# A change to a kernel

A Trainium2 kernel in raw Bass. Each change is traced through the code before it is run; then its result is given, and at the end why.

## The inputs

From the reference program:

~~~python
D_MODEL = 1024
BATCH = 1
SEQ = 1024
DEPTH = 2
HEAD_DIM = 64
Q_HEADS = 8
KV_HEADS = 2
GROUP = Q_HEADS // KV_HEADS
ATTN_WIDTH = Q_HEADS * HEAD_DIM
KV_WIDTH = KV_HEADS * HEAD_DIM
WINDOW = 128
BLOCK = 128
POOL_WIDTH = D_MODEL - ATTN_WIDTH
POOL_WINDOWS = (2, 4, 8, 16)
POOL_GROUPS = len(POOL_WINDOWS)
POOL_GC = POOL_WIDTH // POOL_GROUPS
EVEN_IN = ATTN_WIDTH + 2 * KV_WIDTH + ATTN_WIDTH + POOL_WIDTH + POOL_WIDTH
EVEN_MIX = ATTN_WIDTH + POOL_WIDTH
CONV_WIDTH = D_MODEL
CONV_K = 31
ODD_IN = 3 * CONV_WIDTH
EPS = 1e-6
NEG = -1e30
N_EVEN = (DEPTH + 1) // 2
N_ODD = DEPTH // 2
DEPTH_2 = 1
N_META = 16
D_MIX = D_MODEL
D_ATTN = D_MIX // 2
N_ATTN_HEADS = D_ATTN // HEAD_DIM
D_CONV = D_MIX - D_ATTN
N_CONV_GROUPS = D_CONV // HEAD_DIM
CONV_WIDTH_2 = 3
D_FF = 4 * D_MODEL
Q_BLOCK = 128
EPS_2 = 1e-5
NEG_INF = -1e30
D_IN_PROJ = 3 * D_ATTN + N_ATTN_HEADS + 3 * D_CONV
_drawn_inputs = setup_inputs
def setup_inputs(seed=0):
    out = dict(first_inputs(seed))
    for name, value in second_inputs(seed + 1).items():
        if name != "x":
            out[name + "_2"] = value
    return out
def setup_inputs(seed=0):
    import zlib
    import numpy as np
    out = dict(_drawn_inputs(seed))
    spreads = {}
    factors = {'a_sinks': 3.003,
     'c_ln_b': 3.596,
     'norm_mix_g_2': 3.249,
     'out_norm_g_2': 40.784,
     'norm_mlp_g_2': 12.432,
     'final_norm_g_2': 19.163}
    for name, (base, spread) in spreads.items():
        noise = np.random.default_rng([zlib.crc32(name.encode()), seed]).standard_normal(out[name].shape)
        drawn = base * np.exp(spread * noise) if base else spread * noise
        out[name] = __import__('jax').numpy.asarray(drawn.astype(out[name].dtype))
    for name, factor in factors.items():
        out[name] = (out[name] * factor).astype(out[name].dtype)
    return out
~~~

## The kernel

This version passes the check below. Parts that the changes do not touch are left out, as marked.

~~~python
from contextlib import ExitStack
import concourse.bass as bass
from concourse import mybir
ALU = mybir.AluOpType
ACT = mybir.ActivationFunctionType
AX = mybir.AxisListType
F32 = mybir.dt.float32
F32R = mybir.dt.float32r
BF16 = mybir.dt.bfloat16
I32 = mybir.dt.int32
P = 128
S = 1024
D = 1024
KD = D // P
NB = S // P
HALF = 512
# ... lines 17 to 22 left out
MA = (META + HALF) // 2
# ... lines 24 to 122 left out
def pieces(lo, hi):
    while lo < hi:
        end = min(hi, (lo // HALF + 1) * HALF)
        yield lo, end
        lo = end
def build(nc, x, meta, weights, gains, taps, pool_w, pool_scale, conv_w, b_f, sinks, final_g, out):
    with ExitStack() as ctx:
# ... lines 130 to 150 left out
        o_rb = top[0] + 4 * META
        RBM = fixed("RBM", [P, L])
        RB = RBM[:, META:]
        IDENT = fixed("IDENT", [P, P])
        GROUPS = fixed("GROUPS", [P, P])
        IDENTB = fixed("IDENTB", [P, P], BF16)
        MASKB = fixed("MASKB", [P, P], BF16)
        COLSEL = fixed("COLSEL", [P, 15])
        ROWSEL = fixed("ROWSEL", [8, 8, P])
        GAINS = fixed("GAINS", [P, NGAIN, KD])
        PSCALE = fixed("PSCALE", [P, 4])
        CONVW = fixed("CONVW", [P, 4, 3])
        BF = fixed("BF", [8, 1])
        SINKS = fixed("SINKS", [P, HEADS])
        EPS = fixed("EPS", [P, 2])
        o_dist = top[0]
        DIST = fixed("DIST", [P, 2 * P])
        INVC = fixed("INVC", [P, 16])
        o_rt = top[0]
        RT = fixed("RT", [8, P])
        RR = fixed("RR", [8, P])
        SMALL = fixed("SMALL", [P, 96])
        area = top[0]
        assert area + 75904 <= nc.sbuf_usable_end, (area, nc.sbuf_usable_end)
        XTOK = at("XTOK", [P, NB, D], area)
        SQ = at("SQ", [P, 2, S], area + 61440)
        SSUM = at("SSUM", [P, S], area + 61440 + 8192)
        P0 = at("P0", [P, 18, S], area)
        PW = at("PW", [P, 4, P], area + 73728)
        VT0 = at("VT0", [P, NB, P], o_x)
        BIAS = at("BIAS", [P, HEADS, 2 * P], o_x + 4096)
        YT0 = at("YT0", [P, 2, GROUP * HD], o_x + 12288)
        SS0 = at("SS0", [P, 2, GROUP, 2 * P], o_x + 14336)
        PT0 = at("PT0", [P, 2 * GROUP, P], o_x + 22528)
        PAD = [at(f"PAD{n}", [P, 16 + S], o_x + 14336 + 4160 * n) for n in range(2)]
        XD0 = nc.dram_tensor("x_kept0", (P, KD, S), F32, kind="Internal").ap()
        G1 = at("G1", [P, KD, TAPS - 1 + S], area)
        YG = at("YG", [P, KD, S], area + 33728)
        SQH = at("SQH", [P, 2, 2, HALF], area + 66496)
        SSUMH = (RBM[:, 0:HALF], RBM[:, HALF:S])
        RTH = (RT, RR)
        TAPW = at("TAPW", [P, KD, TAPS], area + 74688)
        ONES = at("ONES", [P, P], o_dist)
        XMT = G1[0:META, 1, TAPS - 1:]
        K2 = at("K2", [P, 4, L], area + 16896)
        KL2 = at("KL2", [P, 4, L], area + 16896, F32R)
        CU = G1[:, 0:4, 0:L]
        Q2 = at("Q2", [P, 4, S], area + 33536)
        QL2 = at("QL2", [P, 4, S], area + 33536, F32R)
        VF = [at(f"VF{n}", [P, L], area + 49920 + 4160 * n) for n in range(2)]
        T2 = [at(f"T2_{n}", [P, L], area + 49920 + 4160 * n) for n in range(2)]
        CUMH = at("CUMH", [8, L], area + 58240, F32R)
        CUML = at("CUML", [8, L], area + 54080, F32R)
        KH2 = at("KH2", [P, L], o_x + 27648, F32R)
        QH2 = at("QH2", [P, S], area + 49920, F32R)
        MXH = at("MXH", [8, P], o_rt, F32R)
        MXL = at("MXL", [8, P], o_rt + 512, F32R)
        o_m = (area + 58240, o_xh + 25600)
        KE = [[at(f"KE{r}{e}", [P, LP], o_m[r] + 4608 * e, F32R) for e in range(2)] for r in range(2)]
        QE = [[at(f"QE{r}{e}", [P, S], o_m[r] + 9216 + 4096 * e, F32R) for e in range(2)] for r in range(2)]
        o_s = (o_xh, o_xh + 12800)
        KK = [at(f"KK{e}", [P, LP], o_s[e], F32R) for e in range(2)]
        QQ = [at(f"QQ{e}", [P, S], o_s[e] + 4608, F32R) for e in range(2)]
        QM = [at(f"QM{e}", [P, S], o_s[e] + 8704, F32R) for e in range(2)]
        VX = at("VX", [P, NB + 1, 4, 3 * HD], o_x)
        SQ2 = [at(f"SQ2_{n}", [P, HALF], o_xh + 43008 + 2048 * n) for n in range(2)]
        PT2 = [at(f"PT2_{n}", [P, HALF], o) for n, o in enumerate((o_xh + 47104, o_rb, o_rb + 2048))]
        HN = at("HN", [P, 2, HD], o_dist + 512)
        YH = at("YH", [P, 4, L], area + 16896, F32R)
        YL = at("YL", [P, 4, S], area + 33536, F32R)
        CVH = at("CVH", [P, 4, S], o_xh + 49152, F32R)
        CVL = at("CVL", [P, 4, TAPS - 1 + S], area, F32R)[:, :, 0:L]
        XD = nc.dram_tensor("x_kept", (P, KD, S), F32, kind="Internal").ap()
        CUMD = nc.dram_tensor("cum_rows", (HEADS, 2, L), F32, kind="Internal").ap()
        AH = at("AH", [P, 2, FG, S], area, F32R)
        AL = at("AL", [P, 2, FG, S], area + 32768, F32R)
        TM = at("TM", [P, 2, S], area + 65536)
        GFIN = at("GFIN", [P, D], o_xh)
        OT = at("OT", [P, 4, D], o_xh + 4096)
        OSQ = at("OSQ", [P, D], o_xh + 20480)
        PS = ctx.enter_context(nc.psum_tensor("PS", [P, 8 * HALF], F32))
        def slot(n):
            return PS[:, (n % 2) * S:(n % 2 + 1) * S]
        def out_slot(b):
            return PS[:, (b % 4) * S:(b % 4 + 1) * S]
        def bank(b, n=1):
            return PS[:, b * HALF:(b + n) * HALF]
        def sem(name):
            return ctx.enter_context(nc.semaphore(name))
        x_in = [sem(f"x_in{b}") for b in range(NB)]
        small_in = sem("small_in")
        taps_in = sem("taps_in")
        meta_in = sem("meta_in")
        gfin_in = sem("gfin_in")
        w_in = [sem(f"w_in{u}") for u in range(NW)]
        w_hi = [sem(f"w_hi{u}") for u in range(NW)]
        w_ready = sem("w_ready")
        consts = sem("consts")
        psum_full = sem("psum_full")
        evacuated = sem("evacuated")
        x_hi = sem("x_hi")
        x_split = sem("x_split")
        squared = sem("squared")
        sq_added = sem("sq_added")
        n_sum = sem("n_sum")
        n_root = sem("n_root")
        n_inv = sem("n_inv")
        n_wide = sem("n_wide")
        n_rb = sem("n_rb")
        step = Signal(sem("vector_step"))
        astep = Signal(sem("scalar_step"))
        gate_done = sem("gate_done")
        pooled = sem("pooled")
        pool_out = sem("pool_out")
        pool_taken = sem("pool_taken")
        v0_turned = sem("v0_turned")
        v0_ready = sem("v0_ready")
        s0_ready = sem("s0_ready")
        s0_max = sem("s0_max")
        p0_ready = sem("p0_ready")
        pt0_ready = sem("pt0_ready")
        pt0_copied = sem("pt0_copied")
        o0_ready = sem("o0_ready")
        yt0_ready = sem("yt0_ready")
        ya_turned = sem("ya_turned")
        ya_ready = sem("ya_ready")
        half_full = sem("half_full")
        bank_free = [sem(f"bank_free{n}") for n in range(4)]
        h_squared = [sem("squared_a"), sem("squared_b")]
        h_added = [sem("sq_added_a"), sem("sq_added_b")]
        h_sum = [sem("n_sum_a"), sem("n_sum_b")]
        h_root = [sem("n_root_a"), sem("n_root_b")]
        h_inv = [sem("n_inv_a"), sem("n_inv_b")]
        h_wide = [sem("n_wide_a"), sem("n_wide_b")]
        h_new = [sem("x_new_a"), sem("x_new_b")]
        h_scaled = [sem("x_scaled_a"), sem("x_scaled_b")]
        cf_ready = [sem("cf_ready_a"), sem("cf_ready_b")]
        cf_mid = [sem("cf_mid_a"), sem("cf_mid_b")]
        cn_ready = [sem("cn_ready_a"), sem("cn_ready_b")]
        cn_silu = [sem("cn_silu_a"), sem("cn_silu_b")]
        y1_ready = [sem("y1_ready_a"), sem("y1_ready_b")]
        mu_sum = sem("mu_sum")
        tap_product = sem("tap_product")
        tap_added = sem("tap_added")
        diag_ready = sem("diag_ready")
        taps_run = sem("taps_run")
        group_ready = sem("group_ready")
        m_scaled = sem("m_scaled")
        m_turned = sem("m_turned")
        m_root = sem("m_root")
        m_hi = sem("m_hi")
        m_split = sem("m_split")
        f_log = sem("f_log")
        y2_ready = sem("y2_ready")
        y2_hi = sem("y2_hi")
        y2_split = sem("y2_split")
        cv_hi = sem("cv_hi")
        cv_split = sem("cv_split")
        sem_init = sem("attention_init")
        x0_kept = sem("x0_kept")
        x0_back = sem("x0_back")
        x_kept = sem("x_kept")
        x_back = sem("x_back")
        z_ready = sem("z_ready")
        cum_hi = sem("cum_hi")
        cum_lo = sem("cum_lo")
# ... lines 317 to 354 left out
        UNITS0 = 2 * NB
# ... lines 356 to 359 left out
        def unit2(n):
# ... lines 361 to 363 left out
            for j in UNITS2[half][i]:
                q0 = max(half * HALF, P * j - META)
                w = (half + 1) * HALF - q0
# ... lines 367 to 390 left out
        def tokens(h):
            return slice(h * HALF, (h + 1) * HALF)
        def conv_out(h):
            return slice(0, HALF) if h == 0 else slice(TAPS - 1 + HALF, TAPS - 1 + S)
# ... lines 395 to 420 left out
        def _(sp):
# ... lines 422 to 475 left out
            for p in range(P_IN2B + 6):
# ... lines 477 to 482 left out
                if 0 <= k < KD:
                    if k == 0:
                        sp.wait_ge(x0_kept, 16 * 4)
                        sp.wait_ge(ya_ready, UNITS0)
# ... lines 487 to 634 left out
        def _(pe):
            full = Signal(psum_full)
            def transposes_in():
                pe.wait_ge(consts, 2)
                for b in range(NB):
# ... lines 640 to 642 left out
                    for k in range(KD):
                        last = nc.tensor.transpose(slot(b)[:, k * P:(k + 1) * P], XTOK[:, b, k * P:(k + 1) * P], IDENT[:])
                    full.by(last)
            def three(dst, wh, wl, xh, xl, first, last, cols=None):
                for n, (w, v) in enumerate(((wh, xh), (wh, xl), (wl, xh))):
                    for a, b in cols or ((0, HALF), (HALF, S)):
# ... lines 649 to 651 left out
            def chunk(p, x_ready, meta=False, hooks=None):
# ... lines 653 to 656 left out
                for k in range(KD):
# ... lines 658 to 661 left out
                    if meta:
                        three(bank(4 + c % 2)[:, 0:MA], *w, XHM[:, k, 0:MA], XLM[:, k, 0:MA], k == 0, k == KD - 1,
                              ((0, MA),))
                        m = three(slot(use), *w, XH[:, k, :], XL[:, k, :], k == 0, k == KD - 1,
                                  ((MA - META, HALF), (HALF, S)))
                    else:
                        m = three(slot(use), *w, XH[:, k, :], XL[:, k, :], k == 0, k == KD - 1)
                m.then_inc(psum_full, 1)
            def half_job(p, job, x_ready=None, hooks=()):
                n, h = JOB[job], job[2]
                u = p % NW
                pe.wait_ge(w_ready, p + 1)
                if n >= 4:
                    wait_freed(pe, JOBS[n - 4])
                for k in range(KD):
                    for at_k, hook in hooks:
                        if at_k == k:
                            hook()
                    if x_ready is not None:
                        pe.wait_ge(x_split, x_ready + k + 1)
                    m = three(ring(job), WH[:, u, k * P:(k + 1) * P], WL[:, u, k * P:(k + 1) * P],
                              XH[:, k, tokens(h)], XL[:, k, tokens(h)], k == 0, k == KD - 1, ((0, HALF),))
                m.then_inc(half_full, 1)
            def front_job(p, job, before, x_ready=None, hooks=()):
                u = p % NW
                pe.wait_ge(w_ready, p + 1)
                wait_freed(pe, JOBS[JOB[job] - 4])
                if before is not None:
                    wait_freed(pe, before)
                parts = ((ring(job)[:, 0:LA], 0, LA), (beyond(job[1]), LA, LA + LB))
                for k in range(KD):
                    for at_k, hook in hooks:
                        if at_k == k:
                            hook()
                    if x_ready is not None:
                        pe.wait_ge(x_split, x_ready + k + 1)
                    for dst, a, b in parts:
                        m = three(dst, WH[:, u, k * P:(k + 1) * P], WL[:, u, k * P:(k + 1) * P],
                                  XHM[:, k, a:b], XLM[:, k, a:b], k == 0, k == KD - 1, ((0, b - a),))
                m.then_inc(half_full, 1)
            def key_job(p, job, before, hooks=()):
                u = p % NW
                pe.wait_ge(w_ready, p + 1)
                wait_freed(pe, JOBS[JOB[job] - 4])
                for dst, a, b in ((ring(job)[:, 0:LA], 0, LA), (beyond(job[1]), LA, LA + LB)):
                    if a == LA:
                        wait_freed(pe, before)
                    for k in range(KD):
                        for at_k, hook in hooks:
                            if at_k == k and a == 0:
                                hook()
                        m = three(dst, WH[:, u, k * P:(k + 1) * P], WL[:, u, k * P:(k + 1) * P],
                                  XHM[:, k, a:b], XLM[:, k, a:b], k == 0, k == KD - 1, ((0, b - a),))
                m.then_inc(half_full, 1)
            def norm_sum(n):
                pe.wait_ge(consts, 7)
                pe.wait_ge(sq_added, (KD - 1) * (n + 1))
                for b in range(NB):
                    m = nc.tensor.matmul(bank(6)[0:8, 0:P], COLSEL[:, 7 - b:15 - b], SSUM[:, b * P:(b + 1) * P],
                                         start=b == 0, stop=b == NB - 1, skip_group_check=True)
                m.then_inc(n_sum, 1)
            def norm_wide(n):
                pe.wait_ge(n_inv, n + 1)
                for b in range(NB):
                    m = nc.tensor.matmul(bank(6, 2)[:, b * P:(b + 1) * P], ROWSEL[:, b, :], RR[:],
                                         start=True, stop=True, skip_group_check=True)
                m.then_inc(n_wide, 1)
            def half_sum(h, e):
                pe.wait_ge(h_added[h], (KD - 1) * (e + 1))
                for b in range(4):
                    m = nc.tensor.matmul(bank(4 + h)[0:8, 0:P], COLSEL[:, 7 - b:15 - b], SSUMH[h][:, b * P:(b + 1) * P],
                                         start=b == 0, stop=b == 3, skip_group_check=True)
                m.then_inc(h_sum[h], 1)
            def half_wide(h, e):
                pe.wait_ge(h_inv[h], e + 1)
                for b in range(4):
                    m = nc.tensor.matmul(bank(4 + h)[:, b * P:(b + 1) * P], ROWSEL[:, b, :], RTH[h][:],
                                         start=True, stop=True, skip_group_check=True)
                m.then_inc(h_wide[h], 1)
            def block0():
                pe.wait_ge(evacuated, USE0 + V0 + 1)
                for b in range(NB):
                    m = nc.tensor.transpose(bank(6, 2)[:, b * P:(b + 1) * P], P0[:, V0, b * P:(b + 1) * P], IDENT[:])
                m.then_inc(v0_turned, 1)
                pe.wait_ge(evacuated, USE0 + 14)
                pe.wait_ge(small_in, 16 * 6)
                pe.wait_ge(pooled, 4)
                pe.wait_ge(v0_ready, 1)
                def pool_mix(g):
                    if g == 0:
                        pe.wait_ge(evacuated, USE0 + 18)
                    elif g == 1:
                        pe.wait_ge(s0_max, UNITS0)
                    else:
                        pe.wait_ge(pool_taken, g - 1)
                    for h in range(2):
                        m = nc.tensor.matmul(slot(g + 1)[:, h * HALF:(h + 1) * HALF], PW[:, g, :],
                                             P0[:, U0 + g, h * HALF:(h + 1) * HALF], start=True, stop=True)
                    m.then_inc(pool_out, 1)
                def gate_steps(n, ks):
                    p = 14 + n
                    u = p % NW
                    for k in ks:
                        if k == 0:
                            pe.wait_ge(w_ready, p + 1)
                            pe.wait_ge(evacuated, USE0 + p)
                        m = three(slot(1), WH[:, u, k * P:(k + 1) * P], WL[:, u, k * P:(k + 1) * P], XH[:, k, :], XL[:, k, :],
                                  k == 0, k == KD - 1)
                        if k == KD - 1:
                            m.then_inc(psum_full, 1)
                def beside(t, part):
                    n = 2 + 2 * t + part
                    if n < 4 * KD:
                        gate_steps(n // KD, (n % KD,))
                    else:
                        pool_mix(n - 4 * KD)
                def scores(t):
                    n, half = divmod(t, 2)
                    r = half * HD
                    if t >= 1:
                        pe.wait_ge(s0_max, t)
                    k0 = P if n == 0 else 0
                    for j in range(GROUP):
                        m = nc.tensor.matmul(slot(0)[:, j * 2 * P + k0:(j + 1) * 2 * P],
                                             P0[r:r + HD, Q0 + j, n * P:(n + 1) * P],
                                             P0[r:r + HD, K0, (n - 1) * P + k0:(n + 1) * P],
                                             start=True, stop=True)
                    m.then_inc(s0_ready, 1)
                def keys_down(t):
                    pe.wait_ge(p0_ready, t + 1)
                    if t >= 1:
                        pe.wait_ge(pt0_copied, t)
                    first = 1 if t < 2 else 0
                    for j in range(GROUP):
                        for h in range(first, 2):
                            m = nc.tensor.transpose(bank(4, 2)[:, (2 * j + h) * P:(2 * j + h + 1) * P],
                                                    SS0[:, t % 2, j, h * P:(h + 1) * P], IDENT[:])
                    m.then_inc(pt0_ready, 1)
                def values(t):
                    n, half = divmod(t, 2)
                    first = 1 if n == 0 else 0
                    pe.wait_ge(pt0_copied, t + 1)
                    if t >= 1:
                        pe.wait_ge(yt0_ready, t)
                    for j in range(GROUP):
                        for h in range(first, 2):
                            m = nc.tensor.matmul(bank(6)[:, j * HD:(j + 1) * HD], PT0[:, 2 * j + h, :],
                                                 VT0[:, n - 1 + h, half * HD:(half + 1) * HD],
                                                 start=h == first, stop=h == 1)
                    m.then_inc(o0_ready, 1)
                def turn(t):
                    pe.wait_ge(yt0_ready, t + 1)
                    if t >= 1:
                        pe.wait_ge(ya_ready, t)
                    for m_ in range(2):
                        m = nc.tensor.transpose(bank(7)[:, m_ * P:(m_ + 1) * P], YT0[:, t % 2, m_ * P:(m_ + 1) * P],
                                                IDENT[:])
                    m.then_inc(ya_turned, 1)
                scores(0)
                gate_steps(0, (0, 1))
                for t in range(UNITS0):
                    if t + 1 < UNITS0:
                        scores(t + 1)
                    beside(t, 0)
                    keys_down(t)
                    beside(t, 1)
                    values(t)
                    if t >= 1:
                        turn(t - 1)
                turn(UNITS0 - 1)
                pool_mix(2)
                pool_mix(3)
            def mean1(h, first, end):
                for i in range(first, end):
                    c = ((0, 1, 2, 3, 4, 5, 6, 7), (0, 1, 2, 3, 4, 5, 6, 7))[h][i]
                    if c == ADD_GROUP:
                        pe.wait_ge(tap_added, (TAPS - 1) * (h + 1))
                    elif (c, h) in TAP_GROUPS:
                        pe.wait_ge(group_ready, TAP_GROUPS.index((c, h)) + 1)
                    else:
# ... lines 842 to 846 left out
            def run_taps(b):
# ... lines 848 to 855 left out
                for i in range(TAP_BATCH[part], TAP_BATCH[part + 1]):
                    j = taps_of(h)[i]
                    m = nc.tensor.matmul(bank(6), diagonal(b, i - TAP_BATCH[part]),
                                         G1[:, c, h * HALF + j:(h + 1) * HALF + j], start=i == 0, stop=i == TAPS - 1,
# ... lines 860 to 989 left out
            def values(n):
# ... lines 991 to 999 left out
                for j, q0, a, w in tiles:
                    keys = min(P, L - P * j)
                    m = nc.tensor.matmul(o[:, q0 - half * HALF:q0 - half * HALF + w],
# ... lines 1003 to 1030 left out
            def heads_conv(c):
# ... lines 1032 to 1036 left out
                for h in range(2):
                    m = nc.tensor.matmul(bank(6 + h), GROUPS[:], Q2[:, c, h * HALF:(h + 1) * HALF],
                                         start=True, stop=True)
                m.then_inc(yc_sum, 1)
            def out2(n, ks):
# ... lines 1042 to 1047 left out
                for k in ks:
# ... lines 1049 to 1054 left out
                    m = three(slot(use), WH[:, u, k * P:(k + 1) * P], WL[:, u, k * P:(k + 1) * P], xh, xl,
# ... lines 1056 to 1058 left out
            def mlp():
                def first_kind(c, use, g):
                    for j in range(FG):
# ... lines 1062 to 1068 left out
                        for k in range(KD):
                            pe.wait_ge(x_split, X_MLP + k + 1)
                            m = three(slot(uu), WH[:, cc % NW, k * P:(k + 1) * P], WL[:, cc % NW, k * P:(k + 1) * P],
                                      XH[:, k, :], XL[:, k, :], k == 0, k == KD - 1)
                        m.then_inc(psum_full, 1)
                def second_kind(c, use, g):
                    gp = g % 2
                    for j in range(FG):
                        cc = c + j
                        pe.wait_ge(w_ready, cc + 1)
                        for e in range(2):
                            uu = use + 2 * j + e
                            pe.wait_ge(evacuated, uu - 1)
                            for k in range(FG):
                                pe.wait_ge(a_split, FG * g + k + 1)
                                w0 = (e * FG + k) * P
                                m = three(slot(uu), WH[:, cc % NW, w0:w0 + P], WL[:, cc % NW, w0:w0 + P],
# ... lines 1086 to 1150 left out
        def _(act):
            for t, src in ((GAINS, gains), (PSCALE, pool_scale), (CONVW, conv_w), (BF, b_f),
                           (SINKS, sinks), (PW, pool_w)):
# ... lines 1154 to 1201 left out
            for t in range(UNITS0):
# ... lines 1203 to 1210 left out
                ins.then_inc(pt0_copied, 1)
                if t + 1 < UNITS0:
# ... lines 1213 to 1217 left out
            for h in range(2):
                for k in range(KD):
                    if h == 0 and k == 0:
                        act.wait_ge(ya_ready, UNITS0)
# ... lines 1222 to 1224 left out
                    if h == 0 and k >= 4:
                        act.wait_ge(pool_taken, k - 3)
# ... lines 1227 to 1241 left out
            def tap_products(p):
                while made[0] < 2 * TAPS:
# ... lines 1244 to 1247 left out
                    tap, col = TAPW[:, ADD_GROUP, j:j + 1], G1[:, ADD_GROUP, h * HALF + j:(h + 1) * HALF + j]
# ... lines 1249 to 1260 left out
            def sigmoid_b(h, i):
                job = (N_B, GLU_ORDER[i], h)
                wait_full(act, job)
                freed_by(nc.scalar.activation(G1[:, GLU_ORDER[i], TAPS - 1 + h * HALF:TAPS - 1 + (h + 1) * HALF], ring(job),
# ... lines 1265 to 1538 left out
        def _(dve):
# ... lines 1540 to 1544 left out
                                       op0=ALU.mult, op1=ALU.subtract).then_inc(x_split, 1)
            def half_lo(h, x_ready, k, src):
                dve.wait_ge(x_hi, x_ready[h] + k + 1)
                v.tensor_tensor(XL[:, k, tokens(h)], src, XH[:, k, tokens(h)].bitcast(F32),
                                ALU.subtract).then_inc(x_split, 1)
            def half_add(h, e, k):
                dve.wait_ge(h_squared[h], KD * e + k + 1)
                if k >= 2:
                    dve.wait_ge(h_added[h], (KD - 1) * e + k - 1)
                so_far = bank(SQ_BANK[h, e])
                v.tensor_tensor(so_far if k < KD - 1 else SSUMH[h], so_far, SQH[:, h, k % 2, :],
                                ALU.add).then_inc(h_added[h], 1)
            def half_inverse(h, e):
                dve.wait_ge(h_root[h], e + 1)
                v.reciprocal(RTH[h][:], RTH[h][:]).then_inc(h_inv[h], 1)
            def add_square(n, k, sq=SQ, ssum=SSUM):
                if k == 0:
                    return
                dve.wait_ge(squared, KD * n + k + 1)
                if k >= 2:
                    dve.wait_ge(sq_added, (KD - 1) * n + k - 1)
                v.tensor_tensor(ssum[:], sq[:, 0, :] if k == 1 else ssum[:], sq[:, k % 2, :],
                                ALU.add).then_inc(sq_added, 1)
            def norm(n):
                dve.wait_ge(n_root, n + 1)
                v.reciprocal(RR[:], RT[:]).then_inc(n_inv, 1)
                dve.wait_ge(n_wide, n + 1)
                v.tensor_copy(RB[:], bank(6, 2)).then_inc(n_rb, 1)
                dve.wait_ge(n_rb, n + 1)
            def take(c, dst):
                use = USE[c]
                dve.wait_ge(psum_full, use + 1)
                v.tensor_copy(dst, slot(use)).then_inc(evacuated, 1)
                dve.wait_ge(evacuated, use + 1)
            for b in range(NB):
                dve.wait_ge(psum_full, b + 1)
                v.tensor_copy(X[:, :, b * P:(b + 1) * P], slot(b).rearrange("p (k t) -> p k t", k=KD)).then_inc(evacuated, 1)
            dve.wait_ge(evacuated, NB)
            for k in range(KD):
                lo(X_IN0, k, X[:, k, :], G_PRE0)
            for k in range(KD):
                add_square(N_PRE0, k)
            norm(N_PRE0)
            with dve.Fori(0, U0 // 2 + 2) as i:
                for u in range(2):
                    use = USE0 + u
                    dve.wait_ge(psum_full, i * 2 + (use + 1))
                    v.tensor_tensor(P0[:, i * 2 + u, :], slot(use), RB[:], ALU.mult).then_inc(evacuated, 1)
            dve.wait_ge(x0_kept, 16 * 4)
            then(v.memset(PAD[0][:, 0:16], 0.0))
            then(v.memset(PAD[1][:, 0:16], 0.0))
            def windows(g):
                u = P0[:, U0 + g, :]
                then(v.tensor_copy(PAD[0][:, 16:], u))
                a = 0
                for lvl in range(g + 1):
                    sh = 1 << lvl
                    then(v.tensor_tensor(PAD[1 - a][:, 16:], PAD[a][:, 16:], PAD[a][:, 16 - sh:16 + S - sh], ALU.add))
                    a = 1 - a
                w = WINDOWS[g]
                then(v.tensor_tensor(PAD[a][:, 16:16 + w], PAD[a][:, 16:16 + w], INVC[:, 0:w], ALU.mult))
                then(v.tensor_tensor(P0[:, U0 + g, 0:w], PAD[a][:, 16:16 + w], P0[:, U0 + g, 0:w], ALU.subtract))
                v.scalar_tensor_tensor(out=P0[:, U0 + g, w:], in0=PAD[a][:, 16 + w:], scalar=1.0 / w,
                                       in1=P0[:, U0 + g, w:], op0=ALU.mult, op1=ALU.subtract).then_inc(pooled, 1)
                dve.wait_ge(pooled, g + 1)
            dve.wait_ge(evacuated, USE0 + 10)
            dve.wait_ge(consts, 34)
            for c in range(4):
                windows(c)
                dve.wait_ge(psum_full, USE0 + 10 + c + 1)
                v.tensor_tensor(P0[:, GA0 + c, :], slot(USE0 + 10 + c), RB[:], ALU.mult).then_inc(evacuated, 1)
            dve.wait_ge(v0_turned, 1)
            v.tensor_copy(VT0[:].rearrange("p a b -> p (a b)"), bank(6, 2)).then_inc(v0_ready, 1)
            for h in range(HEADS):
                then(v.tensor_scalar(BIAS[:, h, :], DIST[:], 2.0 ** -(h + 1), None, ALU.mult))
            def take_gate(g):
                use = USE0 + 14 + g
                dve.wait_ge(psum_full, use + 1)
                v.tensor_tensor(P0[:, GB0 + g, :], slot(1), RB[:], ALU.mult).then_inc(evacuated, 1)
            def mixed(g):
                dve.wait_ge(pool_out, g + 1)
                dve.wait_ge(gate_done, 4 + g + 1)
                gb = P0[:, GB0 + g, :]
                v.scalar_tensor_tensor(out=gb, in0=slot(g + 1), scalar=PSCALE[:, g:g + 1], in1=gb,
                                       op0=ALU.mult, op1=ALU.mult).then_inc(pool_taken, 1)
            def maxima0(t):
                n, half = divmod(t, 2)
                dve.wait_ge(s0_ready, t + 1)
                if t >= 2:
                    dve.wait_ge(pt0_ready, t - 1)
                if t >= 1:
                    dve.wait_ge(s0_max, t)
                k0 = P if n == 0 else 0
                mx = SMALL[:, 48:52]
                for j in range(GROUP):
                    ins = v.tensor_tensor_reduce(SS0[:, t % 2, j, k0:], slot(0)[:, j * 2 * P + k0:(j + 1) * 2 * P],
                                                 BIAS[:, half * GROUP + j, k0:], QK_SCALE, -3e38, ALU.add, ALU.max,
                                                 SMALL[:, 48 + j:49 + j])
                then(ins)
                sinks_ = SINKS[:, half * GROUP:(half + 1) * GROUP]
                then(v.tensor_tensor(mx, mx, sinks_, ALU.max))
                then(v.tensor_scalar(SMALL[:, 8 * (t % 2):8 * (t % 2) + 4], mx, -1.0, None, ALU.mult))
                v.tensor_tensor(SMALL[:, 32 + 4 * (t % 4):36 + 4 * (t % 4)], sinks_, mx,
                                ALU.subtract).then_inc(s0_max, 1)
            def output0(t):
                n, half = divmod(t, 2)
                dve.wait_ge(p0_ready, t + 1)
                if t >= 1:
                    dve.wait_ge(yt0_ready, t)
                den = SMALL[:, 52:56]
                then(v.tensor_tensor(den, SMALL[:, 16 + 4 * (t % 4):20 + 4 * (t % 4)],
                                     SMALL[:, 32 + 4 * (t % 4):36 + 4 * (t % 4)], ALU.add))
                then(v.reciprocal(SMALL[:, 56:60], den))
                dve.wait_ge(o0_ready, t + 1)
                if t >= 2:
                    dve.wait_ge(ya_turned, t - 1)
                for j in range(GROUP):
                    ins = v.tensor_scalar(YT0[:, t % 2, j * HD:(j + 1) * HD], bank(6)[:, j * HD:(j + 1) * HD],
                                          SMALL[:, 56 + j:57 + j], None, ALU.mult)
                ins.then_inc(yt0_ready, 1)
            def gate0(t):
                n, half = divmod(t, 2)
                dve.wait_ge(ya_turned, t + 1)
                if t == 0:
                    dve.wait_ge(gate_done, 4)
                ga = P0[:, GA0 + 2 * half:GA0 + 2 * half + 2, n * P:(n + 1) * P]
                v.tensor_tensor(ga, bank(7)[:, 0:2 * P].rearrange("p (a b) -> p a b", a=2), ga,
                                ALU.mult).then_inc(ya_ready, 1)
            maxima0(0)
            for t in range(UNITS0):
                if t + 1 < UNITS0:
                    maxima0(t + 1)
                if t % 4 == 2:
                    take_gate(t // 4)
                output0(t)
                if t >= 1:
# ... lines 1681 to 1691 stand in the diff
            def add_output(h, stage, e, gain, ks):
                if stage == OUT0:
                    dve.wait_ge(x0_back, 16 * KD)
                for k in ks:
                    if k == 0:
                        dve.wait_ge(h_wide[h], e + 1)
                    wait_freed(dve, (stage, k, h))
                    y, x_ = YG[:, k, tokens(h)], X[:, k, tokens(h)]
                    scaled = bank(ADD_BANK[h, e]) if (h, e) in ADD_BANK else y
                    if k >= 1:
                        dve.wait_ge(h_new[h], KD * (e == H_POST1) + k)
                    then(v.scalar_tensor_tensor(out=scaled, in0=y, scalar=GAINS[:, gain, k:k + 1], in1=bank(4 + h),
                                                op0=ALU.mult, op1=ALU.mult))
                    v.tensor_tensor(x_, x_, scaled, ALU.add).then_inc(h_new[h], 1)
                    if k >= 3:
                        half_add(h, e + 1, k - 2)
            def scaled_lo(h, e, x_ready, gain, ks):
                n = KD * (e == H_MIX)
                for k in ks:
                    if k == 0:
                        dve.wait_ge(h_wide[h], e + 1)
                        dve.wait_ge(h_new[h], n + KD)
                    if k < KD:
                        if k >= 2:
                            dve.wait_ge(x_split, x_ready[h] + k - 1)
                        v.scalar_tensor_tensor(out=bank(SCALED_BANKS[h, e][k % 2]), in0=X[:, k, tokens(h)],
                                               scalar=GAINS[:, gain, k:k + 1], in1=bank(4 + h), op0=ALU.mult,
                                               op1=ALU.mult).then_inc(h_scaled[h], 1)
                    if k >= 1:
                        half_lo(h, x_ready, k - 1, bank(SCALED_BANKS[h, e][(k - 1) % 2]))
            def glu(h, i):
                g = GLU_ORDER[i]
                wait_full(dve, (N_A, g, h))
                wait_freed(dve, (N_B, g, h))
                dst = G1[:, g, TAPS - 1 + h * HALF:TAPS - 1 + (h + 1) * HALF]
                freed_by(v.tensor_tensor(dst, ring((N_A, g, h)), dst, ALU.mult), (N_A, g, h))
            def conv(h, g, first=0, end=TAPS):
                acc = bank(7)
                for i in range(first, end):
                    j = taps_of(h)[i]
                    src, tap = G1[:, g, h * HALF + j:(h + 1) * HALF + j], TAPW[:, g, j:j + 1]
                    if i == 0:
                        wait_freed(dve, (N_A, g, h))
                        dve.wait_ge(x_split, X_IN1[1] + KD)
                        then(v.tensor_scalar(acc, src, tap, GAINS[:, G_DWB, g:g + 1], ALU.mult, ALU.add))
                    elif i < TAPS - 1:
                        then(v.scalar_tensor_tensor(out=acc, in0=src, scalar=tap, in1=acc, op0=ALU.mult, op1=ALU.add))
                    else:
                        v.scalar_tensor_tensor(out=src, in0=src, scalar=tap, in1=acc, op0=ALU.mult,
                                               op1=ALU.add).then_inc(cf_ready[h], 1)
                        dve.wait_ge(cf_ready[h], CONV_GROUPS[h].index(g) + 1)
            def mids(h, between=None):
                dve.wait_ge(mu_sum, h + 1)
                for k in range(KD):
                    if k == 6 and between is not None:
                        between()
                    y = G1[:, k, conv_out(h)]
                    v.scalar_tensor_tensor(out=y, in0=bank(5), scalar=-1.0 / D, in1=y, op0=ALU.mult,
                                           op1=ALU.add).then_inc(cf_mid[h], 1)
                    if k >= 2:
                        half_add(h, H_LN, k - 1)
                half_add(h, H_LN, KD - 1)
            def normed(h, between=None):
                dve.wait_ge(h_wide[h], H_LN + 1)
                dve.wait_ge(cf_mid[h], KD)
                for k in range(KD + 2):
                    if k < KD:
                        y = G1[:, k, conv_out(h)]
                        v.scalar_tensor_tensor(out=y, in0=y, scalar=GAINS[:, G_LNG, k:k + 1], in1=bank(4 + h),
                                               op0=ALU.mult, op1=ALU.mult).then_inc(cn_ready[h], 1)
                    if 1 <= k <= KD:
                        dve.wait_ge(cn_silu[h], k)
                        wait_freed(dve, (N_G, k - 1, h))
                        y = G1[:, k - 1, conv_out(h)]
                        if k >= 3:
                            dve.wait_ge(x_split, X_OUT1[h] + k - 2)
                        v.tensor_tensor(bank(GATED_BANKS[h][(k - 1) % 2]), y, YG[:, k - 1, tokens(h)],
                                        ALU.mult).then_inc(y1_ready[h], 1)
                    if k >= 2:
                        dve.wait_ge(y1_ready[h], k - 1)
# ... lines 1772 to 1882 left out
            def take_long(c, dst, add=None):
                use, rows = USE[c], dst.shape[0]
                dve.wait_ge(psum_full, use + 1)
                a, b = bank(4 + c % 2)[0:rows, 0:MA], slot(use)[0:rows, MA - META:]
# ... lines 1887 to 1898 left out
            for c in range(4):
# ... lines 1900 to 1908 left out
                v.tensor_tensor(CU[:, c, META:], slot(use), t, ALU.mult).then_inc(evacuated, 1)
# ... lines 1910 to 1927 left out
            for c in range(4):
# ... lines 1929 to 1931 left out
                elif c == 1:
                    dve.wait_ge(cum_kept, 32)
                elif c >= 2:
# ... lines 1935 to 1976 left out
            def output2(m):
# ... lines 1978 to 1983 left out
                v.tensor_copy(Q2[own, c, half * HALF:(half + 1) * HALF], bank(2 + m % 2)[own, :]).then_inc(o2_taken, 1)
            def norms(m):
# ... lines 1986 to 1989 left out
                v.tensor_copy(K2[own, c, half * HALF:(half + 1) * HALF], bank(4)[own, :]).then_inc(hn_kept, 1)
# ... lines 1991 to 2037 left out
            for k in range(KD):
# ... lines 2039 to 2042 left out
                v.tensor_tensor(X[:, k, :], X[:, k, :], slot(use), ALU.add).then_inc(evacuated, 1)
# ... lines 2044 to 2052 left out
            def hidden(g, use, i=None):
# ... lines 2054 to 2058 left out
                for j in range(FG):
# ... lines 2060 to 2062 left out
                    v.scalar_tensor_tensor(out=TM[:, j % 2, :], in0=slot(use + j), scalar=0.0, in1=RB[:], op0=ALU.max,
# ... lines 2064 to 2067 left out
            def add_out(use, i=None):
                n_u = 0 if i is None else i * 24
                for e in range(KD):
                    dve.wait_ge(psum_full, n_u + (use + e + 1))
                    v.tensor_tensor(X[:, e, :], X[:, e, :], slot(use + e), ALU.add).then_inc(evacuated, 1)
# ... lines 2073 to 2098 left out
def kernel(**inputs):
# ... lines 2100 to 2105 left out
    k, v, ga, u, gb = w[:, 512:640], w[:, 640:768], w[:, 768:1280], w[:, 1280:1792], w[:, 1792:2304]
    parts = [_stream(np, m) for m in (q, k, v, u, gb, ga, a["ab_w_out"][0])]
# ... lines 2108 to 2146 left out
~~~

## The check

Each version is built for the chip and then run in the instruction-level simulator with its race detector on. The run must end, and the outputs must be finite and agree with the reference within bounds. A version can fail by a data race, a semaphore race, a deadlock, NaN or inf, wrong values, a read of memory that it has not written, or a refusal by the build. The simulator fills memory that was never written with NaN and refuses most reads of bytes that still belong to an earlier tile.

## Change 1, to the kernel above

~~~diff
--- before.py
+++ after.py
@@ -1681,11 +1681,13 @@
                     gate0(t - 1)
             mixed(0)
             gate0(UNITS0 - 1)
-            for g in range(1, 4):
-                mixed(g)
-            dve.wait_ge(pool_taken, 4)
+            mixed(1)
             for h in range(2):
                 for k in range(KD):
+                    if h == 0 and k in (1, 3):
+                        mixed(2 + k // 2)
+                    if h == 0 and k >= 4:
+                        dve.wait_ge(pool_taken, k - 3)
                     half_lo(h, X_OUT0, k, P0[:, GA0 + k if k < 4 else GB0 + k - 4, tokens(h)])
             then(v.memset(G1[:, :, 0:TAPS - 1], 0.0))
             then(v.memset(ONES[:], 1.0))
~~~

### Trace

1. The diff has one hunk, on the Vector queue.
 - Removed: `for g in range(1, 4): mixed(g)` followed by `dve.wait_ge(pool_taken, 4)`, both ahead of all OUT0 low halves.
 - Kept up front: `mixed(1)`. Within h=0, `mixed(2 + k // 2)` now runs at k=1 and k=3.
 - Added: `dve.wait_ge(pool_taken, k - 3)` for h=0, k>=4.
 - Touched: slots 0 and 1 (banks 0-3), P0 blocks GB0..GB0+3, XL, and semaphores `pool_taken`, `x_split`, `pool_out`, `gate_done`.

2. Index check. At k=1, `2 + 1 // 2` = 2; at k=3, `2 + 3 // 2` = 3. All four `mixed` calls occur once and in order 0, 1, 2, 3, so `pool_taken` still ends at 4.

3. Does a low half read an unfinished GB block? k=4 reads GB0 after `pool_taken` >= 1, k=5 reads GB0+1 after 2, k=7 reads GB0+3 after 4. For h=1 all four have been waited for. Blocks k=0..3 are GA, completed by `gate0(15)`; `half_lo` first waits on `x_hi`, and the Scalar queue's first high half waits `act.wait_ge(ya_ready, UNITS0)`, which is 16. These reads are ordered.

4. Can the interleaving deadlock?
 - Vector k=0 needs `x_hi` from the Scalar queue, which shows a wait for `ya_ready` 16; `gate0(15)` has been issued.
 - `mixed(2)` needs `pool_out` 3. `pool_mix(2)` waits `pool_taken` 1, and `turn(15)` before it needs `ya_ready` 15; both are met.
 - `mixed(3)` needs `pool_out` 4. `pool_mix(3)` waits `pool_taken` 2, given by `mixed(1)`.
 - The Scalar queue at k=4 needs `pool_taken` 1, and at k=7 it needs 4; `mixed(3)` is issued at k=3, before Vector needs `x_hi` for k=4.
 No cycle appears in the printed lines. The Scalar lines 1222-1224 and those producing `gate_done` are left out.

5. Does the following G1 memset overwrite a live pool input? G1 shares `area` with P0 and spans 8 x 1054 x 4 = 33728 bytes, reaching U blocks. The k=7 wait for `pool_taken` 4 precedes the memset, and each `mixed(g)` waited for `pool_out` g+1, so the Tensor reads are finished.

6. What else did the removed wait order? Formerly no OUT0 `x_split` increment could occur before `pool_taken` 4. The Tensor queue relies on `pe.wait_ge(x_split, x_ready + k + 1)` in `half_job`. Now the k=0 increment comes before `mixed(2)` and `mixed(3)` are even issued, and the k=1 and k=2 increments come before `mixed(3)`.

7. Which banks hold the pool results at that moment? `slot(n)` takes banks 0-1 for even n and 2-3 for odd n. `pool_mix(2)` writes `slot(3)`, banks 2-3; `pool_mix(3)` writes `slot(4)`, banks 0-1. `mixed(2)` and `mixed(3)` read them. `pool_mix(3)` is the Tensor queue's last block0 step and needs only `pool_taken` 2.

8. What follows on the Tensor queue? A half job checks `pe.wait_ge(w_ready, p + 1)`, then `if n >= 4: wait_freed(...)`. For jobs 0 to 3 there is no bank-free wait. The first one starts its k=0 products into `ring(job)` when `x_split` reaches X_OUT0[0]+1. The body of `ring` is left out. The half phase has four `bank_free` semaphores and a reuse distance of four jobs, while banks 4-7 serve `half_sum`, `half_wide`, `bank(6)` taps and `bank(7)` as convolution accumulator. That points to ring banks 0-3, exactly the pool slots.

9. Concrete schedule: Vector issues `mixed(1)`; Tensor runs `pool_mix(3)` into banks 0-1; Vector's k=0 low half raises `x_split`; Tensor starts job 0, with `start` true at k=0, in a ring bank. Vector then issues `mixed(2)` on banks 2-3, and after two more low halves `mixed(3)` on banks 0-1. Nothing printed makes job 0 wait for `pool_taken` 4. If job 0 uses bank 0, `mixed(3)` would read a projection partial sum over tokens 0-511. The Trainium skill's PSUM page says a Tensor write and a Vector access to one bank and quadrant at once is a collision, with no hardware arbitration.

10. Could the call site close it? The OUT0 call and its hooks are left out; a `pool_taken` wait there would make the change safe. The printed `half_job` has none, and in the earlier version the `x_split` wait already supplied that order.

11. Ranking: the GB reads, the pool inputs and the queue cycle close. The open fault is jobs 0-3 writing banks 0-3 against `mixed(2)` and `mixed(3)`, whose order hung on every `mixed` being issued ahead of the OUT0 low halves. A race report is expected before wrong values are compared. The remaining doubt is the unseen call site and `ring`.

Verdict before the run: it fails with a data race (chance of passing: 27 in 100).

### Result

The version failed with a data race.

~~~text
PsumBankConflict: PSUM bank conflict (core 0): DVE READ(PS) and the earlier PE WRITE(PS) both use PSUM bank 0, partitions 0-31, and nothing orders them: the earlier instruction is PE instruction #1302 and engine DVE is only synchronized with PE instructions through #1296.
Prior Instruction I-3787 :  PE Matmult out=[dt.float32@PS_set:[[4096, 128], [1, 512]]] in=[dt.float32r@XHM_50_set+1056:[[8320, 128], [1, 512]], dt.float32r@WL_53_set+128:[[3072, 128], [1, 128]]] start_tensor_calc=False stop_tensor_calc=False tile_size=(128, 128) tile_position=(0, 0) 
Current Instruction I-15344 : DVE TensorScalarPtr wait:S[gate_done]>=8 out=[dt.float32@P0_76_set+13312:[[18432, 128], [1, 1024]]] in=[dt.float32@PS_set:[[4096, 128], [1, 1024]], dt.float32@PSCALE_63_set+3:[[4, 128], [1, 1]], dt.float32@P0_76_set+13312:[[18432, 128], [1, 1024]]] op0=AluOpType.mult reverse0=False op1=AluOpType.mult reverse1=False apply_transpose=False is_tensor_scalar_addr=False is_scalar_tensor_tensor=True is_tensor_tensor_scan=False negate_second_output=False  update:S[pool_taken]++1
~~~

## Trying a fix

Step 9 found this. PE #1302 is the `WL` by `XH` product of k=1 for a half job in bank 0; DVE is `mixed(3)` reading `slot(4)`, synchronized only through #1296. The Tensor queue needs `pool_taken` 4 before its first half job.

~~~diff
--- before.py
+++ after.py
@@ -832,4 +832,5 @@
                 pool_mix(2)
                 pool_mix(3)
+                pe.wait_ge(pool_taken, 4)
             def mean1(h, first, end):
                 for i in range(first, end):
~~~

The wait puts every later Tensor write after all four pool reads, so both banks of `slot(3)` and of `slot(4)` are closed. `mixed(2)` and `mixed(3)` need only Tensor work issued before it, and the printed high-half waits need no half job, so no cycle appears. No space or count changes. Left-out Scalar and sync lines that leaned on the removed Vector order are the remaining risk, and a small one. Chance of passing: 90 in 100.

The patched version passed the check.

The passing run confirms that the Tensor queue's wait orders the bank 0 pair. It does not show whether the left-out code allows a later wait, and the patched version was not run on a chip. The patch cures the fault. It gives up half-job products before `mixed(3)` finishes; low halves 0 to 2 still precede `mixed(3)`. Issuing `mixed(2)` and `mixed(3)` before low half 0 would also mend it, but would take back that interleaving.

## Why change 1 failed

Accesses by two engines to one PSUM bank and quadrant must be ordered; the message and the PSUM page of the Trainium skill both rest on this. Before the change, every `mixed` ran ahead of the OUT0 low halves, so the Tensor `x_split` wait also protected the pool results. A chip could be harmed, depending on timing: simultaneous access collides with no arbitration, and even without overlap in time the pool result can already be overwritten. Not run on a chip.

The trace in hindsight. Steps 6 to 9 decided it: the lost `x_split` ordering, `slot(4)` in banks 0-1, and no bank-free wait for the first jobs. Step 8's ring placement was inferred from left-out lines; the message confirms bank 0. It also settles step 10's doubt: no unseen wait protected the pair.

Step 11 is false where it sets "jobs 0-3 writing banks 0-3 against `mixed(2)` and `mixed(3)`". `mixed(2)` is issued before low half 1. Until that half finishes, the first half job, which the message's k=1 product #1302, six after #1296, places in bank 0, stays at k=0, and later jobs queue behind it, so banks 2-3 are untouched. Only `mixed(3)` was exposed. The patched version's wait for `pool_taken` 4 covers both, and `mixed(3)` is the one that needed it.

To carry over. When a consumer of PSUM is moved past instructions whose semaphore starts the next matmuls, check which banks those matmuls reuse and whether the old order was their only bank-free guard, counting how far each increment lets the Tensor queue go.
